# A change to a kernel

A Trainium2 kernel in raw Bass. Each change is traced through the code before it is run; then its result is given, and at the end why.

## The inputs

From the reference program:

~~~python
D_MODEL = 1024
BATCH = 1
SEQ = 256
DEPTH = 2
GRID_W = 64
CTX_LEN = 256
N_BRANCH = 3
BRANCH_W = 1024
Q_BLOCK = 128
EPS = 1e-6
ROPE_BASE = 10000.0
NEG_INF = -1e30
MLA_HEADS = 8
MLA_NOPE = 64
MLA_ROPE = 32
MLA_V = 128
MLA_Q_RANK = 384
MLA_KV_RANK = 256
DIFF_HEADS = 8
DIFF_HD = 64
DIFF_V = 2 * DIFF_HD
SWA_HEADS = 16
SWA_KV_HEADS = 4
SWA_GROUP = SWA_HEADS // SWA_KV_HEADS
SWA_HD = 64
WINDOW = 128
IN_SPLITS = (MLA_Q_RANK, MLA_KV_RANK, MLA_ROPE,
             DIFF_HEADS * 2 * DIFF_HD, DIFF_HEADS * 2 * DIFF_HD, DIFF_HEADS * DIFF_V,
             SWA_HEADS * SWA_HD, SWA_KV_HEADS * SWA_HD, SWA_KV_HEADS * SWA_HD,
             N_BRANCH * BRANCH_W, N_BRANCH * D_MODEL)
D_IN = sum(IN_SPLITS)
DEPTH_2 = 4
N_MIXERS = 3
CHUNK = 128
A_WIDTH = 2 * D_MODEL
A_GROUPS = 8
A_GROUP_DIM = A_WIDTH // A_GROUPS
HEAD_DIM = 128
B_HEADS = D_MODEL // HEAD_DIM
B_PATTERNS = ((128, 1), (512, 4), (2048, 16))
N_B_GROUPS = len(B_PATTERNS)
B_WIDTH = B_HEADS * HEAD_DIM
def setup_inputs(seed=0):
    out = dict(first_inputs(seed))
    for name, value in second_inputs(seed + 1).items():
        if name != "x":
            out[name + "_2"] = value
    return out
def setup_inputs(seed=0):
    import zlib
    import numpy as np
    out = dict(_drawn_inputs(seed))
    spreads = {}
    factors = {'b_mod': 3.304,
     'norm_g': 3.666,
     'mla_q_norm': 8.0,
     'mla_kv_norm': 8.0,
     'diff_subln': 6.383,
     'swa_sink': 8.0,
     'b_q_gain_2': 5.345,
     'b_k_gain_2': 6.35}
    for name, (base, spread) in spreads.items():
        noise = np.random.default_rng([zlib.crc32(name.encode()), seed]).standard_normal(out[name].shape)
        drawn = base * np.exp(spread * noise) if base else spread * noise
        out[name] = __import__('jax').numpy.asarray(drawn.astype(out[name].dtype))
    for name, factor in factors.items():
        out[name] = (out[name] * factor).astype(out[name].dtype)
    return out
~~~

## The kernel

This version passes the check below. Parts that the changes do not touch are left out, as marked.

~~~python
import math
from contextlib import ExitStack
import concourse.bass as bass
import numpy as np
from concourse import mybir
F32 = mybir.dt.float32
F32R = mybir.dt.float32r
ALU = mybir.AluOpType
ACT = mybir.ActivationFunctionType
AX_X = mybir.AxisListType.X
P = 128
D = 1024
KD = D // P
CTX_TILES = (0, 1)
LAT_TILES = (2, 3)
ALL_TILES = CTX_TILES + LAT_TILES
# ... lines 17 to 26 left out
NBG = 3
POOLS = (2, 4, 8, 16)
# ... lines 29 to 34 stand in the diff
FIRST = 2
B_LAG = 3
# ... lines 37 to 41 left out
VEC = {}
# ... lines 43 to 45 left out
    VEC[_name] = _at
    _at += _rows
NVEC = _at
# ... lines 49 to 52 left out
class Signals:
    def __init__(self, nc, ctx, known):
        self.nc, self.ctx, self.known = nc, ctx, known
        self.sems, self.count, self.seen = {}, {}, {}
    def sem(self, name):
        if name not in self.sems:
            self.sems[name] = self.ctx.enter_context(self.nc.semaphore(name))
        return self.sems[name]
    def up(self, name, key=None):
        self.count[name] = self.count.get(name, 0) + 1
        self.seen[name, key] = (name, self.count[name])
        return self.sem(name), 1
    def same(self, name, key, other):
# ... lines 66 to 68 left out
    def at(self, name, key=None):
        if not self.known:
            return self.sem(name), 1
        other, value = self.known[name, key]
        if other == "emptied":
            return self.emptied(value)
        return self.sem(other), value
# ... lines 76 to 81 left out
    def filled(self, key):
        b, n = self.bank(key)
        return self.sem(f"bank{b}_filled"), n
    def emptied(self, key):
        b, n = self.bank(key)
        return self.sem(f"bank{b}_emptied"), n
    def empties(self, key):
        return self.sem(f"bank{self.bank(key)[0]}_emptied"), 1
class Unit:
    def __init__(self, kind, key, tiles, left, src, rows, col, width, **more):
        self.kind, self.key, self.tiles, self.left, self.width = kind, key, tiles, left, width
        kt = rows // P
        self.chunks = [(src, k, min(KT, kt - k), col, width) for k in range(0, kt, KT)]
        self.kt = kt
        self.more = more
        self.at = []
        self.riders = []
        self.pfirst = self.plast = None
def plan():
    steps, chunks, to_split = [], [], []
    def modulation_unit(l, j):
        return Unit("mod", ("mod", l, j), (0,), ("cond",), ("w_mod", l), D, 512 * j, 512)
# ... lines 104 to 106 left out
    def place(u):
        u.pfirst = len(to_split)
        for n, chunk in enumerate(u.chunks):
            u.at.append(len(chunks))
            if u.kind != "mod":
                to_split.append(len(chunks))
            chunks.append(chunk)
            if u.key in CARRIERS and n % 2:
                sums, m = riding.pop(0)
                sums.at.append(len(chunks))
                u.riders.append((n, sums, m))
# ... lines 118 to 154 stand in the diff
        gemm("mla_c", ("qc", l), qt, ("h", l), w_in, D, OFF_QC, QR, off=0)
        steps.append(("mla_norm", l, "q", qt))
# ... lines 157 to 296 left out
C_PART = {"q": ("qc", slice(0, QR), 0), "kv": ("kvc", slice(QR, QR + KVR), 4)}
# ... lines 298 to 303 left out
    return CTX_TILES if t in CTX_TILES else ALL_TILES
# ... lines 305 to 310 left out
def program(nc, dram, out, known):
    ctx = ExitStack()
    with ctx:
        S = Signals(nc, ctx, known)
        steps, chunks, to_split = plan()
        units = [s[1] for s in steps if s[0] == "gemm"]
        top = [(nc.sbuf_base + 63) // 64 * 64]
        def place(name, shape, dt=F32, at=None):
            size = 4 * int(np.prod(shape[1:]))
            where = top[0] if at is None else at
            if at is None:
                top[0] += (size + 31) // 32 * 32
            return nc.alloc_sbuf_tensor_at(name, shape, dt, offset=where)
        X_AT = top[0]
        X = place("x", [P, 4, D])
        H_AT = top[0]
        HH = place("h_high", [P, KD, 512], F32R)
        HL = place("h_low", [P, KD, 512], F32R)
        RAW = place("w_raw", [P, RAW_SLOTS, KT, 512])
        WH_AT = top[0]
        WH = place("w_high_part", [P, PART_SLOTS, KT, 512], F32R)
        WL = place("w_low_part", [P, PART_SLOTS, KT, 512], F32R)
        MORE = place("w_raw_more", [P, 2 * PART_SLOTS, KT, 512], at=WH_AT)
        STG = place("stage", [P, 3072])
        PTS = place("probs_turned", [P, 1536])
        MODROW = PTS[:, 1024:1280]
        RT = place("rope_tmp", [P, 512])
        R = top[0]
# ... lines 339 to 357 left out
        MC = place("mla_c", [P, 4, QR + KVR + ROT], at=R + 3 * K16 + 20480)
        CH = place("c_high", [P, 5, 512], F32R, at=R + 3 * K16)
        CL = place("c_low", [P, 5, 512], F32R, at=R + 3 * K16 + 10240)
        XN = place("x_normed", [P, 4, D], at=R + 3 * K16)
# ... lines 362 to 369 left out
        JUNK = place("squares_junk", [P, 2, D], at=R)
        U = place("a_u", [P, 2, 2048], at=R)
        VV = place("a_v", [P, 2, 2048], at=R + K16)
        WIDEH = place("wide_high", [P, 16, 256], F32R, at=R + 2 * K16)
# ... lines 374 to 377 left out
        QTB = place("b_q_turned", [P, NBG, BH, 256], at=R)
        KTB = place("b_k_turned", [P, NBG, BH, 256], at=R + 24576)
# ... lines 380 to 390 left out
        CSM = place("rope_mla", [P, 2, 2, 32])
        CSB = place("rope_b", [P, 2, 2, 32])
        SMASK = place("tril", [P, 1, P])
        VCOL = place("vec_cols", [P, NVEC])
        VCOL2 = place("vec2_cols", [P, NVEC2])
        CCOL = place("cond_cols", [P, 2 * KD])
        COND = place("cond", [P, KD, 2])
        SIGC = place("cond_sigmoid", [P, KD, 2])
        UNUSED = place("table_results", [P, 32])
        MODV = place("mod_cols", [P, 2, 24, 2])
        HA = place("h_scale", [P, 2, KD, 2])
# ... lines 402 to 408 left out
        NM = place("neg_max", [P, 8, 2])
# ... lines 410 to 415 left out
        STAT = place("stats", [P, 3, 32])
# ... lines 417 to 421 left out
        POOL = {"wide": (0, 1, 2, 3), "turn": (4, 5), "out": (6, 7), "turn4": (4, 5, 6, 7)}
# ... lines 423 to 430 left out
        def spare(n):
            return STG[:, 2048 + 512 * (n % 2):2560 + 512 * (n % 2)]
        def ps(key):
            return banks[S.bank(key)[0]]
# ... lines 435 to 448 left out
        before_norm = {before[1].key for before, step in zip(busy, busy[1:]) if before[0] == "gemm" and
                       step[0] in ("norm", "mla_norm")}
        def turns_inside(u):
# ... lines 452 to 465 stand in the diff
            if n >= 4:
# ... lines 467 to 520 left out
        def parted(u, t):
            l, cols = u.key[1], slice(P * t, P * t + P)
# ... lines 523 to 537 left out
        @block.sync
        def _(sp):
# ... lines 540 to 547 stand in the diff
                raw, (landed, _) = landing(c)
                sp.dma_start(raw[:, 0:kt, 0:width], chunk_src(c)).then_inc(landed, 16)
# ... lines 550 to 561 stand in the diff
                    sp.wait_ge(*S.at("x_updated", (5, t, j)))
                sp.dma_start(out[0, P * (t - 2):P * (t - 2) + P, :], X[:, t, :]).then_inc(S.sem("stored"), 16)
            sp.wait_ge(S.sem("stored"), 32)
        @block.gpsimd
        def _(pool):
            nc.gpsimd.memset(ONES[:, :], 1.0).then_inc(*S.up("ones"))
            def load(dst, src, name):
                pool.dma_start(dst, src).then_inc(S.sem(name), 16)
            def rows(name, src, at, count, which):
                load(ROWS[at:at + count, which, :], src, "rows_landed")
            def mix_maps(l, qt):
# ... lines 573 to 578 left out
                for n, (t, h) in enumerate(todo):
# ... lines 580 to 584 left out
                    nc.gpsimd.tensor_tensor(p0, p0, p1, ALU.add).then_inc(*S.up("maps_mixed", (l, t, h)))
# ... lines 586 to 599 left out
            rows("c_scale", dram["c_scale_2"].rearrange("l (k p) -> (l k) p", p=P), VEC2["c_scale"], 16, 1)
            rows("b_q", dram["b_q_gain_2"].rearrange("l g p -> (l g) p"), VEC2["b_q"], 3, 1)
# ... lines 602 to 609 stand in the diff
                    load(LAMV[:, l, n, :], dram[name][l:l + 1, :].to_broadcast([P, 64]), "small_landed")
                load(SINK[:, l, :], dram["swa_sink"][l:l + 1, :].to_broadcast([P, SH]), "small_landed")
# ... lines 612 to 616 left out
            for m in range(2):
                pool.wait_ge(*S.filled(("s", 0, 1, ALL_TILES[-1], DH - 1, m)))
            pool.wait_ge(S.sem("acc_saved"), 16)
            load(ACC[:, :, :].rearrange("p t d -> p (t d)"), acc_spill, "acc_back")
            load_window(0, ALL_TILES)
            for h in (SH - 2, SH - 1):
                pool.wait_ge(*S.filled(("s", 0, 2, ALL_TILES[-1], h, 0)))
# ... lines 624 to 639 left out
            pool.wait_ge(*S.filled(("turn", "acc", 1, KD - 1)))
# ... lines 641 to 647 left out
            load(MT[:, :, 256:384], dram["k_pool"][:, P:256, P:256].rearrange("g p n -> p g n"), "pool_landed")
            load_spatial(1)
# ... lines 650 to 656 stand in the diff
            uses = [0] * 8
            waited = set()
            late = []
# ... lines 660 to 671 left out
            def once(event):
                sem, value = event
                if (str(sem), value) not in waited:
                    waited.add((str(sem), value))
                    pe.wait_ge(sem, value)
            def turn_late(n, pieces):
                for piece in pieces:
                    late.append((n, piece))
# ... lines 680 to 692 stand in the diff
                        turn(*late.pop(0)[1])
                    if u.more.get("head") and n == 1:
# ... lines 695 to 706 left out
                    pe.wait_ge(*S.at("w_low", c))
                    slot = part_of[c] % PART_SLOTS
                    for t in u.tiles:
# ... lines 710 to 725 left out
                        elif t == u.tiles[-1]:
                            mm.then_inc(*S.up("w_used", c))
                if turned and not turns_inside(u):
                    turn_qk(turned)
            def ride(u, n, pool="out"):
                c = u.at[n]
                k0 = u.chunks[n][1]
# ... lines 733 to 740 stand in the diff
                last = n == len(u.chunks) - 1
                for kk in range(KT):
                    for half in range(2):
                        a = 32 * (2 * kk + half)
                        mm = pe.matmul(banks[b][a:a + 2, 0:256], COND[:, k0 + kk, :],
                                       raw[:, kk, 256 * half:256 * half + 256], start=(n == 0), stop=last)
                if last:
                    mm.then_inc(*fills(b))
                    S.same("w_used", c, f"bank{b}_filled")
                else:
                    mm.then_inc(*S.up("w_used", c))
            def turn(key, parts, pool="turn", after=()):
                for event in after:
                    once(S.at(*event))
                b = take(pool, key)
                for src, col in parts:
                    p, m = src.shape
                    mm = pe.transpose(banks[b][0:m, col:col + p], src, IDENT[0:p, 0:p])
                mm.then_inc(*fills(b))
            def vectors():
                pe.wait_ge(S.sem("rows_landed"), 16 * 11)
                turn(("vec", 0), [(ROWS[0:NVEC, 0, :], 0)])
                turn(("vec", 1), [(ROWS[0:NVEC2, 1, :], 0)])
            def condition():
                pe.wait_ge(S.sem("cond_landed"), 32)
                pe.wait_ge(S.sem("ident_landed"), 16)
                turn("cond", [(ROWS[0:2 * KD, 2, :], 0)])
            def small():
                pass
# ... lines 770 to 777 stand in the diff
                b = take("turn", ("turn", "mod", l, j))
# ... lines 779 to 783 left out
            def select(l, j, pool):
                once(S.emptied((("mod", l, j), 0)))
                once(S.at("selection"))
                b = take(pool, ("turn", "mod", l, j))
                for f in range(4):
                    mm = pe.matmul(banks[b][:, 2 * f:2 * f + 2], MODROW[0:98, P * (f % 2):P * (f % 2) + P],
                                   SEL[0:98, f // 2, :], start=True, stop=True)
# ... lines 791 to 801 stand in the diff
                                for kk in (k, k + 1) for t in LAT_TILES], "turn4",
                               [("x_updated", (1 + i, t, half))
                                for t in LAT_TILES]) for k in (4 * half, 4 * half + 2)])
            def mla_norm(l, part, tiles):
                pass
            def turn_c(l, part, tiles):
                turn_late(3 if part == "kv" else 0,
                          [(("turn", "c", l, k), [(MC[:, t, P * k:P * k + P], P * t) for t in tiles], "turn4",
                            [("c_normed", (l, part))]) for k in C_PIECES[part]])
            def turn_qk(u):
                width, pieces = qk_parts(u)
# ... lines 813 to 997 left out
            def turn_b():
                pieces = [(("turn", "by", k // 2),
# ... lines 1000 to 1004 left out
            def c_pool(q):
                pe.wait_ge(S.sem("pool_landed"), 32)
# ... lines 1007 to 1016 left out
                    mm.then_inc(*fills(b))
# ... lines 1018 to 1024 stand in the diff
                        gate_diagonals=gate_diagonals, gates=gates, final_norm=final_norm, mask_spatial=mask_spatial,
# ... lines 1026 to 1030 left out
        def _(act):
            prepared = [0]
            spares = [0]
# ... lines 1034 to 1036 left out
            def load_table(func):
                n = tables[0]
                tables[0] += 1
                nc.scalar.activation(UNUSED[:, n:n + 1], IDENT[:, 0:1], func)
            def link(ins):
                ins.then_inc(*S.up("scalar_step"))
                act.wait_ge(*S.nth("scalar_step", S.count["scalar_step"]))
            def prepare(upto):
                while prepared[0] < min(upto, len(to_split)):
                    n = prepared[0]
                    c = to_split[n]
# ... lines 1048 to 1054 stand in the diff
            def take_spare():
                n = spares[0]
                spares[0] += 1
                if n >= 2:
                    act.wait_ge(*S.nth("spare_read", n - 1))
                return spare(n)
            def gemm(u, turned):
                if turned and turns_inside(u):
                    prepare(u.plast + PART_SLOTS - 1)
# ... lines 1064 to 1072 stand in the diff
                    take_out(u, t)
                    if turned:
# ... lines 1075 to 1095 left out
            def take_out(u, t):
                w = u.width
                for key in ((u.key, t),):
                    src = ps(key)
                    if u.kind == "update":
                        l, j = u.more["l"], u.more["j"]
                        cols = slice(512 * j, 512 * j + 512)
# ... lines 1103 to 1105 left out
                        last = nc.scalar.activation(JUNK4[:, t, cols], X[:, t, cols], ACT.Square,
# ... lines 1107 to 1170 left out
                    elif u.kind == "b_qk":
                        n = stage_no[key]
                        st = stage(n)
                        for h in range(4):
                            last = nc.scalar.activation(st[:, P * h:P * h + P], src[:, P * h:P * h + P], ACT.Square,
# ... lines 1176 to 1196 left out
            def vectors():
                for n, (dst, rows) in enumerate(((VCOL, NVEC), (VCOL2, NVEC2))):
                    act.wait_ge(*S.filled(("vec", n)))
                    nc.scalar.copy(dst[:, :], ps(("vec", n))[:, 0:rows]).then_inc(*S.empties(("vec", n)))
# ... lines 1201 to 1205 left out
            def small():
                act.wait_ge(*S.at("lam_sums"))
                link(nc.scalar.activation(LAMS[:, :, :], LAMS[:, :, :], ACT.Exp))
                S.same("lam_exp", None, "scalar_step")
            def modulation(l, j):
# ... lines 1211 to 1221 stand in the diff
                    else:
                        for j in range(2):
                            act.wait_ge(*S.at("x_updated", (l - 1, t, j)))
                    last = nc.scalar.activation(JUNK[:, t - 2, :], X[:, t, :], ACT.Square, accum_out=STAT[:, 0, t:t + 1])
                if l > 1:
                    last.then_inc(*S.up("squares", l))
                act.wait_ge(*S.at("variance", l))
                a, b = tiles[0], tiles[-1] + 1
                nc.scalar.activation(STAT[:, 1, a:b], STAT[:, 1, a:b], ACT.Sqrt).then_inc(*S.up("deviation", l))
                if l < 2:
                    act.wait_ge(*S.at("x_inverse", l))
                    for half in range(2):
                        cols = slice(512 * half, 512 * half + 512)
                        for t in CTX_TILES:
                            nc.scalar.activation(XN[:, t, cols], X[:, t, cols], ACT.Copy,
# ... lines 1237 to 1244 stand in the diff
                    dst = take_spare()
                    if k % 2 == 0:
                        act.wait_ge(*S.filled(key))
                        for s in range(2):
                            last = nc.scalar.activation(dst[:, 256 * s:256 * s + 256],
                                                        ps(key)[:, 256 * s:256 * s + 256], ACT.Identity,
                                                        scale=HA[:, l, k, s:s + 1], bias=MODV[:, l, k, s:s + 1])
# ... lines 1252 to 1257 stand in the diff
                    ins = nc.scalar.activation(dst, src, ACT.Copy)
                else:
                    ins = nc.scalar.activation(dst, src, ACT.Identity, scale=scale)
                ins.then_inc(*S.up("turned_high", key))
            def turn_h2(i, half):
                for k in (4 * half, 4 * half + 2):
                    key = ("turn", "h2", i, k // 2)
                    act.wait_ge(*S.filled(key))
                    for q in range(2):
                        col = VEC["gain2"] + KD * i + k + q
                        last = nc.scalar.activation(HH[:, k + q, 0:256], ps(key)[:, 256 * q:256 * q + 256],
                                                    ACT.Identity, scale=VCOL[:, col:col + 1])
                    last.then_inc(*S.up("turned_high", key))
                if half:
                    prepare(by_key[first_unit[i]].pfirst + 2 + PART_SLOTS)
            def mla_norm(l, part, tiles):
                unit, cols, at = C_PART[part]
                load_table(ACT.Sqrt)
                for t in tiles:
                    act.wait_ge(*S.emptied(((unit, l), t)))
                    last = nc.scalar.activation(PTS[:, cols], MC[:, t, cols], ACT.Square,
# ... lines 1279 to 1282 left out
                nc.scalar.activation(STAT[:, 1, at + tiles[0]:at + 4], STAT[:, 1, at + tiles[0]:at + 4],
                                     ACT.Sqrt).then_inc(*S.up("c_deviation", (l, part)))
            def turn_c(l, part, tiles):
# ... lines 1286 to 1291 left out
            def turn_qk(u):
                for n in range(len(u.tiles)):
                    turn_piece(u, n)
            def turn_piece(u, n):
                width, pieces = qk_parts(u)
# ... lines 1297 to 1412 left out
            def turn_wide(i, q):
                for h in range(2):
                    k = 4 * q + 2 * h
                    key = ("turn", "wide", i, k // 2)
                    if i == 2:
                        act.wait_ge(*S.filled(key))
                        for n in range(2):
                            col = VEC2["c_scale"] + k + n
                            last = nc.scalar.activation(WIDEH[:, k + n, :], ps(key)[:, 256 * n:256 * n + 256],
# ... lines 1422 to 1456 left out
            def store():
# ... lines 1458 to 1464 stand in the diff
                        gate_diagonals=gate_diagonals, gates=gates, final_norm=final_norm, mask_spatial=mask_spatial,
# ... lines 1466 to 1470 left out
        def _(dve):
            v = nc.vector
            prepared = [0]
            spares = [0]
            by_key = {u.key: u for u in units}
            modulated = set()
            carried = {sums.at[m] - 1: (sums.at[m], sums, m) for u in units for _, sums, m in u.riders}
            def link(ins):
                ins.then_inc(*S.up("vector_step"))
                dve.wait_ge(*S.nth("vector_step", S.count["vector_step"]))
            def prepare(upto):
                while prepared[0] < min(upto, len(to_split)):
                    c = to_split[prepared[0]]
                    _, _, kt, _, width = chunks[c]
                    dve.wait_ge(*S.at("w_high", c))
# ... lines 1486 to 1492 stand in the diff
                    if c in carried:
                        add_modulation(*carried[c])
            def add_modulation(c, sums, m):
# ... lines 1496 to 1498 left out
                if m == 0:
                    dve.wait_ge(*S.at("cond"))
                    for r in (0, 1):
                        if (l, j) in SUMMED[4 * r:4 * r + 2]:
                            dve.wait_ge(*S.at("pt_used", (0, r, len(items(0, r, ALL_TILES)) - 1)))
                    if SUMMED.index((l, j)) > 1:
                        dve.wait_ge(*S.filled(("turn", "mod") + SUMMED[SUMMED.index((l, j)) - 2]))
                sides = summed_sides(l, j)
                for kk in range(KT):
                    k = KT * m + kk
                    for s in sides:
                        part, scale = mod_sums(l, j)[:, s, :], COND[:, k, s:s + 1]
# ... lines 1511 to 1685 left out
            def rope_in_place(x, n, width, cos, sin, key):
# ... lines 1687 to 1695 left out
                v.tensor_tensor(x, turned, scaled, ALU.add).then_inc(*S.up("staged", key))
                dve.wait_ge(*S.at("staged", key))
            def vectors():
# ... lines 1699 to 1701 left out
                gain = VCOL[:, VEC["gain2"]:VEC["gain2"] + KD]
# ... lines 1703 to 1709 stand in the diff
                for half in range(2):
# ... lines 1711 to 1714 left out
                src = CCOL[:, :].rearrange("p (s k) -> p k s", s=2)
# ... lines 1716 to 1721 stand in the diff
                for l in range(2):
# ... lines 1723 to 1726 left out
                    link(v.tensor_scalar(VCOL[:, c:c + 1], VCOL[:, c:c + 1], 1.0 - lam_init, None, ALU.mult))
                link(v.tensor_scalar(NSINK[:, :, :], SINK[:, :, :], -1.0, None, ALU.mult))
# ... lines 1729 to 1734 stand in the diff
                bias = VCOL[:, f:f + 4].unsqueeze(2).to_broadcast([P, 4, 2])
                cols = MODV[:, l, 4 * j:4 * j + 4, :]
                v.tensor_tensor(cols[:, :, sides], ps(key)[:, 0:8].rearrange("p (f s) -> p f s", s=2)[:, :, sides],
# ... lines 1738 to 1750 stand in the diff
                if l in (1, "final"):
                    link(v.tensor_tensor(STAT[:, 0, a:b], STAT[:, 0, a:b], STAT[:, 0, 4 + a:4 + b], ALU.add))
                v.tensor_scalar(STAT[:, 1, a:b], STAT[:, 0, a:b], 1.0 / D, EPS, ALU.mult,
                                ALU.add).then_inc(*S.up("variance", l))
# ... lines 1755 to 1757 left out
            def norm(l, tiles):
                deviation(l, tiles)
                if l < 2:
                    for half in range(2):
                        cols = slice(512 * half, 512 * half + 512)
                        for t in LAT_TILES:
                            v.tensor_scalar(XN[:, t, cols], X[:, t, cols], STAT[:, 2, t:t + 1], None,
                                            ALU.mult).then_inc(*S.up("normed", (l, t, half)))
# ... lines 1766 to 1772 left out
            def turn_h(l, half):
                if half == 0:
                    return
                def affine(k):
                    key = ("turn", "h", l, k)
                    n = spares[0] + k
                    if n >= 2 and k >= 2:
                        dve.wait_ge(*S.at("spare_read", ("turn", "h", l, k - 2)))
                    dve.wait_ge(*S.filled(key))
                    for s in range(2):
                        ins = v.tensor_scalar(spare(n)[:, 256 * s:256 * s + 256], ps(key)[:, 256 * s:256 * s + 256],
                                              HA[:, l, k, s:s + 1], MODV[:, l, k, s:s + 1], ALU.mult, ALU.add)
                    ins.then_inc(*S.empties(key))
# ... lines 1786 to 1793 stand in the diff
                                    ALU.subtract).then_inc(*S.up("spare_read", key))
# ... lines 1795 to 1800 stand in the diff
                    dve.wait_ge(*S.at("turned_high", key))
# ... lines 1802 to 1809 left out
            def mla_norm(l, part, tiles):
                _, cols, at = C_PART[part]
                a, b = at + tiles[0], at + 4
                dve.wait_ge(*S.at("c_squares", (l, part)))
                v.tensor_scalar(STAT[:, 1, a:b], STAT[:, 0, a:b], 1.0 / (cols.stop - cols.start), EPS, ALU.mult,
                                ALU.add).then_inc(*S.up("c_variance", (l, part)))
                dve.wait_ge(*S.at("c_deviation", (l, part)))
                link(v.reciprocal(STAT[:, 2, a:b], STAT[:, 1, a:b]))
                for t in tiles:
                    ins = v.tensor_scalar(MC[:, t, cols], MC[:, t, cols], STAT[:, 2, at + t:at + t + 1], None, ALU.mult)
                ins.then_inc(*S.up("c_normed", (l, part)))
# ... lines 1821 to 1827 stand in the diff
                    x = MC[:, t:t + 1, QR + KVR:]
                    link(rope(KR[:, t:t + 1, :], x, 1, ROT, CSM[:, 0, t - 2, :], CSM[:, 1, t - 2, :]))
                S.same("k_rot", l, "vector_step")
            def turn_c(l, part, tiles):
# ... lines 1832 to 1838 left out
            def turn_qk(u):
                for n in range(len(u.tiles)):
                    turn_piece(u, n)
            def turn_piece(u, n):
# ... lines 1843 to 1857 left out
                if u.kind in ("rope", "swa_k"):
                    for t in u.tiles[n:n + 1]:
                        key = ("turn", u.key, t)
                        hi, lo, scale = parted(u, t)
# ... lines 1862 to 2102 left out
                    low(key, WIDEL[:, k:k + 2, :], ps(key)[:, :].rearrange("p (k c) -> p k c", k=2),
                        WIDEH[:, k:k + 2, :])
# ... lines 2105 to 2111 stand in the diff
                        gate_diagonals=gate_diagonals, gates=gates, final_norm=final_norm, mask_spatial=mask_spatial,
# ... lines 2113 to 2161 left out
        dram = {name[3:-5]: nc.dram_tensor(name, a.shape, F32, kind="ExternalInput").ap() for name, a in arrays.items()}
# ... lines 2163 to 2168 left out
~~~

## The check

Each version is built for the chip and then run in the instruction-level simulator with its race detector on. The run must end, and the outputs must be finite and agree with the reference within bounds. A version can fail by a data race, a semaphore race, a deadlock, NaN or inf, wrong values, a read of memory that it has not written, or a refusal by the build. The simulator fills memory that was never written with NaN and refuses most reads of bytes that still belong to an earlier tile.

## Change 1, to the kernel above

~~~diff
--- before.py
+++ after.py
@@ -29,6 +29,7 @@
 RAW_SLOTS = 5
 PART_SLOTS = 4
 KT = 2
+FIRST_LANDING = (7, 11, 8, 12, 5, 9, 6, 10, 0, 1, 2, 3, 4, 8, 12, 11, 0, 1, 2, 3, 4)
 LAG = 3
 PV_LAG = LAG + 2
 PT_SLOTS = 3
@@ -118,37 +119,34 @@
                 chunks.append(sums.chunks[m])
         u.plast = len(to_split) - 1
         steps.append(("gemm", u, None))
-        modulation_due()
         if u.riders and u.riders[-1][2] == len(u.riders[-1][1].chunks) - 1:
             steps.append(("modulation",) + u.riders[-1][1].key[1:])
         return u
     def with_turn(before):
         n = max(n for n, step in enumerate(steps) if step[0] == "gemm")
         steps[n] = ("gemm", steps[n][1], before)
-    owed = []
-    def modulation_due():
-        while owed:
-            steps.append(("modulation",) + owed.pop(0))
-    def mod(l, j):
-        place(modulation_unit(l, j))
-        owed.append((l, j))
     steps.append(("condition",))
     steps.append(("norm", 0, ALL_TILES))
     for l in (0, 1):
         qt = ALL_TILES if l == 0 else LAT_TILES
         w_in = ("w_in", l)
         if l == 0:
-            mod(0, 0)
+            place(modulation_unit(0, 0))
             steps.append(("vectors",))
-            mod(0, 1)
-            mod(0, 2)
-            steps.append(("turn_h", l, 0))
-            mod(0, 3)
-            modulation_due()
+            place(modulation_unit(0, 2))
+            steps.append(("modulation", 0, 0))
+            steps.append(("modulation", 0, 2))
+            steps.append(("split_h", (0, 1)))
+            place(modulation_unit(0, 1))
+            steps.append(("split_h", (2, 3)))
+            place(modulation_unit(0, 3))
+            steps.append(("modulation", 0, 1))
+            steps.append(("modulation", 0, 3))
+            steps.append(("split_h", (4, 5, 6, 7)))
         else:
             steps.append(("norm", l, ALL_TILES))
             steps.append(("turn_h", l, 0))
-        steps.append(("turn_h", l, 1))
+            steps.append(("turn_h", l, 1))
         gemm("mla_c", ("kvc", l), ALL_TILES, ("h", l), w_in, D, OFF_KV, KVR + ROT, off=QR)
         steps.append(("mla_norm", l, "kv", ALL_TILES))
         steps.append(("turn_c", l, "kv", ALL_TILES))
@@ -452,14 +450,18 @@
             return len(u.chunks) >= 4
         part_of = {c: n for n, c in enumerate(to_split)}
         summed = {sums.at[m] for u in units for _, sums, m in u.riders}
-        extra = RAW_SLOTS + 2 * PART_SLOTS
+        first = len(FIRST_LANDING)
+        landed_in = list(FIRST_LANDING) + [(c - first) % RAW_SLOTS for c in range(first, len(chunks))]
+        def landed_before(c):
+            same = [b for b in range(max(0, c - first), c) if landed_in[b] == landed_in[c]]
+            return same[-1] if same else None
+        last_in_part = [max(c for c in range(first) if landed_in[c] == RAW_SLOTS + n) for n in range(2 * PART_SLOTS)]
         def landing(c):
-            if c < RAW_SLOTS:
-                return RAW[:, c], (S.sem(f"w_landed{c}"), 16)
-            if c < extra:
-                return MORE[:, c - RAW_SLOTS], (S.sem(f"more_landed{c - RAW_SLOTS}"), 16)
-            n = (c - extra) % RAW_SLOTS
-            return RAW[:, n], (S.sem(f"w_landed{n}"), 16 * ((c - extra) // RAW_SLOTS + 2))
+            n = landed_in[c]
+            times = landed_in[:c + 1].count(n)
+            if n < RAW_SLOTS:
+                return RAW[:, n], (S.sem(f"w_landed{n}"), 16 * times)
+            return MORE[:, n - RAW_SLOTS], (S.sem(f"more_landed{n - RAW_SLOTS}"), 16 * times)
         first_unit = {0: ("av", 0, 0), 1: ("bqk", 0, 0, 0), 2: ("cx", 0), 3: ("av", 3, 0)}
         def stage_free(eng, key):
             n = stage_no[key]
@@ -540,8 +542,8 @@
             def rows(name, src, at, count, which):
                 sp.dma_start(ROWS[at:at + count, which, :], src).then_inc(S.sem("cond_landed"), 16)
             def weights(c):
-                if c >= extra:
-                    before = c - RAW_SLOTS if c >= extra + RAW_SLOTS else c - extra
+                before = landed_before(c)
+                if before is not None:
                     sp.wait_ge(*S.at("w_low" if before in part_of else "mod_added" if before in summed else "w_used",
                                      before))
                 _, _, kt, _, width = chunks[c]
@@ -550,12 +552,10 @@
             rows("c_ctx", dram["c_ctx"].rearrange("(k p) -> k p", p=P), 0, KD, 2)
             rows("c", dram["c"].rearrange("a (k p) -> (a k) p", p=P), KD, KD, 2)
             sp.dma_start(IDENT[:, :], dram["k_ident"]).then_inc(S.sem("ident_landed"), 16)
-            for c in range(RAW_SLOTS):
-                weights(c)
             for t in ALL_TILES:
                 x = dram["ctx"] if t in CTX_TILES else dram["x"]
                 sp.dma_start(X[:, t, :], x[0, P * (t % 2):P * (t % 2) + P, :]).then_inc(S.sem(f"x{t}_landed"), 16)
-            for c in range(RAW_SLOTS, len(chunks)):
+            for c in range(len(chunks)):
                 weights(c)
             for t in LAT_TILES:
                 for j in range(2):
@@ -602,8 +602,10 @@
             rows("b_k", dram["b_k_gain_2"].rearrange("l g p -> (l g) p"), VEC2["b_k"], 3, 1)
             pool.wait_ge(*S.at("w_low", to_split[1]))
             for n in range(2):
+                load(CSM[:, n, :, :], dram["k_rope_mla"][n].rearrange("(t p) f -> p t f", p=P), "rope_mla_landed")
+            pool.wait_ge(*S.at("w_low", to_split[9]))
+            for n in range(2):
                 load(CSH[:, n, :, :], dram["k_rope_hd"][n].rearrange("(t p) f -> p t f", p=P), "tables_landed")
-                load(CSM[:, n, :, :], dram["k_rope_mla"][n].rearrange("(t p) f -> p t f", p=P), "tables_landed")
                 load(CSB[:, n, :, :], dram["k_rope_b"][n].rearrange("(t p) f -> p t f", p=P), "tables_landed")
             for l in range(2):
                 for n, name in enumerate(("diff_lq1", "diff_lk1", "diff_lq2", "diff_lk2")):
@@ -650,7 +652,7 @@
             pool.wait_ge(*S.filled(("turn", "pool", 7)))
             load_gain(1)
             pool.wait_ge(S.sem("small_landed"), 16 * 10)
-            pool.wait_ge(S.sem("tables_landed"), 16 * 6)
+            pool.wait_ge(S.sem("tables_landed"), 16 * 4)
         @block.tensor
         def _(pe):
             turns = {p: 0 for p in POOL}
@@ -680,13 +682,18 @@
             def gemm(u, turned):
                 open_banks = {}
                 if u.kind == "mod":
-                    l, j = u.key[1:]
+                    j = u.key[2]
                     for n in range(len(u.chunks)):
-                        while late and late[0][0] <= n:
-                            turn(*late.pop(0)[1])
-                        if n == 1 and j:
-                            select(l, j - 1, "wide")
-                        ride(u, n, "wide")
+                        if (j, n) == (2, 1):
+                            select(0, 0, "wide")
+                        if (j, n) == (3, 2):
+                            select(0, 1, "wide")
+                        for k in {(2, 2): (0,), (2, 3): (1,), (1, 3): (2,), (3, 0): (3,)}.get((j, n), ()):
+                            turn(*h_piece(0, k, "turn"))
+                        ride(u, n, "out" if j % 2 else "wide")
+                    if j == 3:
+                        for k in (4, 5):
+                            turn(*h_piece(0, k, "turn"))
                     return
                 for n, (src, k0, kt, col, width) in enumerate(u.chunks):
                     while late and late[0][0] <= n:
@@ -733,8 +740,7 @@
                 raw, landed = landing(c)
                 pe.wait_ge(*landed)
                 once(left_ready(u.left, k0))
-                if pool == "wide":
-                    once(S.at("banks_cleared"))
+                once(S.at("banks_cleared"))
                 if n == 0:
                     rider_bank[0] = take(pool, (u.key, 0))
                 b = rider_bank[0]
@@ -770,8 +776,11 @@
             def modulation(l, j):
                 if l or j > 3:
                     sum_up(l, j)
-                elif j > 2:
+                elif j > 1:
                     select(l, j, "wide")
+                    if j == 3:
+                        for k in (6, 7):
+                            turn(*h_piece(0, k, "out"))
             def sum_up(l, j):
                 pe.wait_ge(*S.at("mod_summed", (l, j)))
                 once(S.at("ones"))
@@ -791,11 +800,13 @@
                 mm.then_inc(*fills(b))
             def norm(l, tiles):
                 pass
+            def h_piece(l, k, pool="turn4"):
+                return (("turn", "h", l, k), [(XN[:, t, P * k:P * k + P], P * t) for t in ALL_TILES], pool,
+                        [("normed_ctx" if t in CTX_TILES else "normed", (l, t, k // 4)) for t in ALL_TILES])
             def turn_h(l, half):
-                pieces = [(("turn", "h", l, k), [(XN[:, t, P * k:P * k + P], P * t) for t in ALL_TILES], "turn4",
-                           [("normed_ctx" if t in CTX_TILES else "normed", (l, t, k // 4)) for t in ALL_TILES])
-                          for k in range(KD)]
-                turn_late(half, pieces[4 * half:4 * half + 4])
+                turn_late(half, [h_piece(l, k) for k in range(4 * half, 4 * half + 4)])
+            def split_h(which):
+                pass
             def turn_h2(i, half):
                 turn_late(1 if half else 2, [(("turn", "h2", i, k // 2),
                                [(X[:, t, P * kk:P * kk + P], 256 * (kk - k) + P * (t - 2))
@@ -1018,7 +1029,8 @@
             def store():
                 pass
             todo = dict(gemm=gemm, vectors=vectors, condition=condition, modulation=modulation, norm=norm, small=small,
-                        turn_h=turn_h, turn_h2=turn_h2, mla_norm=mla_norm, turn_c=turn_c, turn_qk=turn_qk,
+                        turn_h=turn_h, split_h=split_h, turn_h2=turn_h2, mla_norm=mla_norm, turn_c=turn_c,
+                        turn_qk=turn_qk,
                         attend_first=attend_first, attend=attend, head_norm=head_norm, turn_y=turn_y,
                         head_squares=head_squares,
                         turn_acc=turn_acc, b_first=b_first,
@@ -1048,7 +1060,7 @@
                     _, _, kt, _, width = chunks[c]
                     raw, landed = landing(c)
                     act.wait_ge(*landed)
-                    act.wait_ge(*S.at("w_used", to_split[n - PART_SLOTS] if n >= PART_SLOTS else RAW_SLOTS + n))
+                    act.wait_ge(*S.at("w_used", to_split[n - PART_SLOTS] if n >= PART_SLOTS else last_in_part[n]))
                     nc.scalar.activation(WH[:, n % PART_SLOTS, 0:kt, 0:width], raw[:, 0:kt, 0:width],
                                          ACT.Copy).then_inc(*S.up("w_high", c))
                     prepared[0] += 1
@@ -1064,9 +1076,11 @@
                     turn_qk(turned)
                     turned = None
                 if u.kind == "mod":
+                    if u.key[2] == 3:
+                        prepare(1)
                     take_modulation(u.key)
-                    if u.key == ("mod", 0, 3):
-                        prepare(1)
+                    if u.key[2] == 3:
+                        prepare(2)
                     return
                 prepare(u.plast + PART_SLOTS)
                 for n, t in enumerate(u.tiles):
@@ -1211,11 +1225,11 @@
                 pass
             def norm(l, tiles):
                 if l == 0:
+                    load_table(ACT.Sqrt)
                     for t in tiles:
                         act.wait_ge(S.sem(f"x{t}_landed"), 16)
                         last = nc.scalar.activation(XN[:, t, :], X[:, t, :], ACT.Square, accum_out=STAT[:, 0, t:t + 1])
                     last.then_inc(*S.up("squares", 0))
-                    load_table(ACT.Sqrt)
                 for t in tiles if l > 1 else ():
                     if l == 2:
                         act.wait_ge(*S.at("x_final", (t, 1)))
@@ -1237,8 +1251,6 @@
                                                  scale=STAT[:, 2, t:t + 1]).then_inc(*S.up("normed_ctx", (l, t, half)))
             def turn_h(l, half):
                 for k in range(KD) if half else ():
-                    if l == 0 and k == 2:
-                        prepare(PART_SLOTS)
                     key = ("turn", "h", l, k)
                     if k == 0:
                         act.wait_ge(*S.at("h_affine", l))
@@ -1252,6 +1264,27 @@
                         last.then_inc(*S.empties(key))
                     act.wait_ge(*S.emptied(key))
                     nc.scalar.activation(HH[:, k, :], dst, ACT.Copy).then_inc(*S.up("turned_high", key))
+            def split_h(which):
+                for k in which:
+                    key = ("turn", "h", 0, k)
+                    if k % 4 == 0:
+                        act.wait_ge(*S.at("h_affine", (0, k // 4)))
+                    dst = take_spare()
+                    if k % 4 != 2:
+                        act.wait_ge(*S.filled(key))
+                        for s in range(2):
+                            cols = slice(256 * s, 256 * s + 256)
+                            last = nc.scalar.activation(dst[:, cols] if k % 2 else HH[:, k, cols], ps(key)[:, cols],
+                                                        ACT.Identity, scale=HA[:, 0, k, s:s + 1],
+                                                        bias=MODV[:, 0, k, s:s + 1])
+                        if k % 4 == 0:
+                            last.then_inc(*S.up("turned_high", key))
+                            continue
+                        last.then_inc(*S.empties(key))
+                    act.wait_ge(*S.emptied(key))
+                    nc.scalar.activation(HH[:, k, :], dst, ACT.Copy).then_inc(*S.up("turned_high", key))
+                    if k > 4:
+                        prepare(k - 3)
             def high(key, dst, src, scale=None):
                 act.wait_ge(*S.filled(key))
                 if scale is None:
@@ -1458,7 +1491,8 @@
                 pass
             by_key = {u.key: u for u in units}
             todo = dict(gemm=gemm, vectors=vectors, condition=condition, modulation=modulation, norm=norm, small=small,
-                        turn_h=turn_h, turn_h2=turn_h2, mla_norm=mla_norm, turn_c=turn_c, turn_qk=turn_qk,
+                        turn_h=turn_h, split_h=split_h, turn_h2=turn_h2, mla_norm=mla_norm, turn_c=turn_c,
+                        turn_qk=turn_qk,
                         attend_first=attend_first, attend=attend, head_norm=head_norm, turn_y=turn_y,
                         head_squares=head_squares,
                         turn_acc=turn_acc, b_first=b_first,
@@ -1486,7 +1520,7 @@
                     s = prepared[0] % PART_SLOTS
                     raw, _ = landing(c)
                     if prepared[0] < PART_SLOTS:
-                        dve.wait_ge(*S.at("w_used", RAW_SLOTS + PART_SLOTS + prepared[0]))
+                        dve.wait_ge(*S.at("w_used", last_in_part[PART_SLOTS + prepared[0]]))
                     v.tensor_tensor(WL[:, s, 0:kt, 0:width], raw[:, 0:kt, 0:width],
                                     WH[:, s, 0:kt, 0:width].bitcast(F32), ALU.subtract).then_inc(*S.up("w_low", c))
                     prepared[0] += 1
@@ -1703,7 +1737,7 @@
                 v.tensor_tensor(gain, gain, VCOL[:, VEC["final_norm"]:VEC["final_norm"] + KD],
                                 ALU.mult).then_inc(*S.up("final_gain"))
             def condition():
-                for b in POOL["wide"]:
+                for b in (POOL["wide"][0], POOL["wide"][2]) + POOL["out"]:
                     ins = v.memset(banks[b][:, :], 0.0)
                 ins.then_inc(*S.up("banks_cleared"))
                 dve.wait_ge(S.sem("ident_landed"), 16)
@@ -1716,6 +1750,7 @@
                 v.tensor_tensor(COND[:, :, :], src, SIGC[:, :, :], ALU.mult).then_inc(*S.up("cond"))
             def small():
                 dve.wait_ge(S.sem("small_landed"), 16 * 10)
+                dve.wait_ge(S.sem("tables_landed"), 16 * 4)
                 link(v.tensor_tensor(LAMP[:, :, :, :], LAMV[:, :, 0::2, :], LAMV[:, :, 1::2, :], ALU.mult))
                 v.tensor_reduce(LAMS[:, :, :], LAMP[:, :, :, :], AX_X, ALU.add).then_inc(*S.up("lam_sums"))
                 dve.wait_ge(*S.at("lam_exp"))
@@ -1729,6 +1764,8 @@
                 S.same("small_ready", None, "vector_step")
             def modulation(l, j):
                 key = ("turn", "mod", l, j)
+                if (l, j) == (0, 3):
+                    prepare(1)
                 dve.wait_ge(*S.filled(key))
                 f = VEC["b_mod"] + 24 * l + 4 * j
                 sides = slice(summed_sides(l, j)[0], 2)
@@ -1738,13 +1775,18 @@
                                 bias[:, :, sides], ALU.add).then_inc(*S.empties(key))
                 dve.wait_ge(*S.emptied(key))
                 modulated.add((l, j))
-                if all((l, q) in modulated for q in range(4)) and ("h", l) not in modulated:
+                for half in range(2) if l == 0 else ():
+                    if j == half + 2:
+                        a = VEC["norm_g"] + 4 * half
+                        g = VCOL[:, a:a + 4].unsqueeze(2).to_broadcast([P, 4, 2])
+                        v.scalar_tensor_tensor(out=HA[:, 0, 4 * half:4 * half + 4, :],
+                                               in0=MODV[:, 0, KD + 4 * half:KD + 4 * half + 4, :], scalar=1.0, in1=g,
+                                               op0=ALU.add, op1=ALU.mult).then_inc(*S.up("h_affine", (0, half)))
+                if l and all((l, q) in modulated for q in range(4)) and ("h", l) not in modulated:
                     modulated.add(("h", l))
                     g = VCOL[:, VEC["norm_g"] + KD * l:VEC["norm_g"] + KD * l + KD].unsqueeze(2).to_broadcast([P, KD, 2])
                     v.scalar_tensor_tensor(out=HA[:, l, :, :], in0=MODV[:, l, KD:2 * KD, :], scalar=1.0, in1=g,
                                            op0=ALU.add, op1=ALU.mult).then_inc(*S.up("h_affine", l))
-                if (l, j) == (0, 3):
-                    prepare(1)
             def deviation(l, tiles):
                 a, b = tiles[0], tiles[-1] + 1
                 dve.wait_ge(*S.at("squares", l))
@@ -1786,8 +1828,6 @@
                 dve.wait_ge(*S.at("h_affine", l))
                 affine(1)
                 for k in range(KD):
-                    if l == 0 and k == 2:
-                        prepare(PART_SLOTS)
                     key = ("turn", "h", l, k)
                     dve.wait_ge(*S.at("turned_high", key))
                     v.tensor_tensor(HL[:, k, :], spare(spares[0] + k), HH[:, k, :].bitcast(F32),
@@ -1795,6 +1835,33 @@
                     if k % 2 and k + 2 < KD:
                         affine(k + 2)
                 spares[0] += KD
+            def split_h(which):
+                def affine(k):
+                    key = ("turn", "h", 0, k)
+                    dst = spare(spares[0] + k - which[0])
+                    if k >= 2:
+                        dve.wait_ge(*S.at("spare_read", ("turn", "h", 0, k - 2)))
+                    dve.wait_ge(*S.filled(key))
+                    if k % 4 == 0:
+                        dve.wait_ge(*S.at("turned_high", key))
+                    for s in range(2):
+                        ins = v.tensor_scalar(dst[:, 256 * s:256 * s + 256], ps(key)[:, 256 * s:256 * s + 256],
+                                              HA[:, 0, k, s:s + 1], MODV[:, 0, k, s:s + 1], ALU.mult, ALU.add)
+                    ins.then_inc(*S.empties(key))
+                if which[0] % 4 == 0:
+                    dve.wait_ge(*S.at("h_affine", (0, which[0] // 4)))
+                for k in which:
+                    key = ("turn", "h", 0, k)
+                    if k % 2 == 0:
+                        affine(k)
+                    if k % 4 == 0:
+                        dve.wait_ge(*S.emptied(key))
+                    dve.wait_ge(*S.at("turned_high", key))
+                    v.tensor_tensor(HL[:, k, :], spare(spares[0] + k - which[0]), HH[:, k, :].bitcast(F32),
+                                    ALU.subtract).then_inc(*S.up("spare_read", key))
+                    if k > 3:
+                        prepare(k - 2 if k < 6 else k - 3)
+                spares[0] += len(which)
             def turn_h2(i, half):
                 for k in (4 * half, 4 * half + 2):
                     key = ("turn", "h2", i, k // 2)
@@ -1821,7 +1888,7 @@
                 if part == "q":
                     return
                 if l == 0:
-                    dve.wait_ge(S.sem("tables_landed"), 16 * 6)
+                    dve.wait_ge(S.sem("rope_mla_landed"), 32)
                 for t in CTX_TILES:
                     v.tensor_copy(KR[:, t, :], MC[:, t, QR + KVR:])
                 for t in LAT_TILES:
@@ -2105,7 +2172,8 @@
             def store():
                 pass
             todo = dict(gemm=gemm, vectors=vectors, condition=condition, modulation=modulation, norm=norm, small=small,
-                        turn_h=turn_h, turn_h2=turn_h2, mla_norm=mla_norm, turn_c=turn_c, turn_qk=turn_qk,
+                        turn_h=turn_h, split_h=split_h, turn_h2=turn_h2, mla_norm=mla_norm, turn_c=turn_c,
+                        turn_qk=turn_qk,
                         attend_first=attend_first, attend=attend, head_norm=head_norm, turn_y=turn_y,
                         head_squares=head_squares,
                         turn_acc=turn_acc, b_first=b_first,
~~~

### Trace

1. Diff in order.
 - `FIRST_LANDING`: 21 landing slots, where 0-4 are RAW and 5-12 are MORE (WH 0-3, then WL 0-3).
 - `plan`: layer 0 modulation runs in order 0, 2, 1, 3, with `split_h` steps in place of `turn_h`.
 - `landing`, `landed_before`, `last_in_part`: semaphores `w_landed{n}`, `more_landed{n}`.
 - Sync queue: the X loads now precede all weights.
 - Pool queue: CSM signals `rope_mla_landed`; CSH and CSB signal `tables_landed`, total 64.
 - PE `gemm`, `ride`, `modulation`, `h_piece`: banks from "wide", "out", "turn".
 - ACT: the `prepare` wait, the mod 3 prepares, an earlier Sqrt table load, and `split_h` (HH, spares, `turned_high`, `w_high`).
 - DVE: the `prepare` wait, the memset of banks 0, 2, 6, 7, the `tables_landed` wait in `small`, HA by halves, and `split_h` (HL, `spare_read`, `w_low`).

2. Chunks. Each mod unit has 1024 rows, so kt = 8 and four chunks. Unit 0 holds chunks 0-3, unit 2 holds 4-7, unit 1 holds 8-11, unit 3 holds 12-15. None enters `to_split`, so `to_split[0]` is 16, and the four-chunk kvc unit gives 16, 17, 18, 19. Landings: 0→7, 1→11, 2→8, 3→12, 4→5, 5→9, 6→6, 7→10, 8-12→0-4, 13→8, 14→12, 15→11, 16-20→0-4.

3. Is a slot overwritten before its last reader? Chunk 13 finds 2 as `same[-1]`, 14 finds 3, 15 finds 1, 16 finds 8, and 20 finds 12, each waiting on `w_used`. Chunk 21 takes slot (21-21)%5 = 0; its range 0..20 holds 8 and 16, and the last is 16, so it waits for `w_low` of 16. A later chunk finds c-5. The landing count is 16 times the uses so far, for example 32 for chunk 13 on `more_landed3`. This closes.

4. Are WH and WL free when first written? `last_in_part` works out to [4, 6, 0, 13, 5, 7, 15, 14]. ACT index 0 waits for `w_used` 4, index 3 for 13; DVE index 2 waits for 15, index 3 for 14. Slot 8 held chunks 2 and 13, and 13 already waited for 2. The waits cover every earlier landing. Closed.

5. Rope tables. CSM is loaded twice on `rope_mla_landed`, 32 in all, and `mla_norm` waits for 32. Two CSH and two CSB loads give 64, matching `16 * 4`. The pool queue waits for `w_low` of `to_split[9]` before those loads. The consumer wait is in `small`, whose place in the step list is in left-out lines; whether it precedes each table reader cannot be checked from the print.

6. Cleared banks. `condition` now clears `POOL["wide"][0]`, `POOL["wide"][2]` and 6, 7. A ride writes only rows 0-1, 32-33, 64-65 and 96-97 of its bank, while `select` multiplies `MODROW[0:98, ...]`, so the rows between must be finite. In "wide", unit 0 takes first and unit 2 takes second at n == 0; `select(0, 0, "wide")` comes third, at n == 1. If `take` goes round the pool in order, unit 2 rides on bank 1, which nobody cleared. The lines of `take` and of `take_modulation` are left out, so this stays a likely NaN rather than a proved one.

7. PE turns for `h`. Pieces 0 and 1 go at unit 2 n = 2, 3; piece 2 at unit 1 n = 3; piece 3 at unit 3 n = 0; 4 and 5 after unit 3; 6 and 7 on "out" after `select(0, 3)`. Does piece 2 wait for a bank that cannot empty? It needs an earlier "turn" bank emptied by `split_h((0, 1))`, which needs `h_affine` (0, 0). DVE raises that in modulation (0, 2), whose select PE issued before unit 1. Pieces 4 and 5 need 2 and 3 emptied, done in `split_h((2, 3))` ahead of unit 3's work on ACT and DVE. Pieces 6 and 7 need the rides of units 1 and 3 evacuated, which ACT does without them. Closed.

8. Prepares up to the last `split_h`. ACT in unit 3 runs `prepare(1)`, then `take_modulation`, then `prepare(2)`: `w_high` exists for chunks 16 and 17, and `prepared[0]` is 2. DVE runs `prepare(1)` at the head of modulation (0, 3), waiting for `w_high` of 16, which ACT issues before its `take_modulation`. No cycle there; DVE's counter is 1.

9. `split_h((4, 5, 6, 7))` on both engines.
 - ACT k=4: waits `h_affine` (0, 1) and the filled bank, writes HH, raises `turned_high`, and takes `continue`.
 - DVE k=4: `affine(4)`, subtract, then `prepare(k - 2)` = `prepare(2)`, waiting for `w_high` of 17, already issued.
 - ACT k=5: raises `empties` and `turned_high`, then `prepare(k - 3)` = `prepare(2)`, which does nothing.
 - DVE k=5: waits `turned_high` 5, subtracts, then `prepare(k - 2 if k < 6 else k - 3)` = `prepare(3)`. Index 2 is chunk 18, and the line `dve.wait_ge(*S.at("w_high", c))` waits for its high part.

10. Who issues `w_high` of 18? ACT's counter is 2, so the next call above 2 is `prepare(k - 3)` at k=6, equal to `prepare(3)`. Before reaching it, ACT at k=6 has k % 4 == 2, skips the branch that reads PSUM, and executes `act.wait_ge(*S.emptied(key))` for ("turn", "h", 0, 6). Its only increment is `ins.then_inc(*S.empties(key))` inside DVE's `affine(6)`.

11. Is `affine(6)` issued before DVE's wait for chunk 18? It is called under `if k % 2 == 0: affine(k)` in the k=6 trip, after the k=5 trip has finished with `prepare(3)`. No look-ahead exists here; the old `affine(k + 2)` call is only in `turn_h`. DVE therefore waits for ACT's `w_high` of 18, and ACT waits for DVE's emptying of piece 6. Each wait stands ahead of the other's increment in a FIFO engine's program; the Trainium skill's PSUM page gives ScalarE and VectorE queues as strict FIFO, so neither increment can be pulled forward.

12. Could an earlier printed call have advanced ACT to 3? ACT's `vectors` and `norm` contain no prepare in the printed parts, and the old `prepare(PART_SLOTS)` at k == 2 of `turn_h` is removed and applied to layer 0 only. The next gemm's `prepare(u.plast + PART_SLOTS)` comes after `split_h`. Could the bank 6 threshold be met by another increment? `emptied` asks for this key's own ordinal on that bank, and later users of the bank come after it. Neither escape exists.

13. Other neighbours. ACT's spares: at k=6 n = 6, needing the fifth `spare_read`, raised by DVE after piece 4, so this wait passes and the emptied wait is the one that holds. The new `scalar_tensor_tensor` reads MODV of units 2 and 3 after `dve.wait_ge(*S.emptied(key))`; operands and shapes [P, 4, 2] agree.

14. Ranking. The cycle between DVE's `prepare(3)` at k=5 and ACT's emptied wait at k=6 is on every schedule and sits before the first layer's first projection can finish. The uncleared bank 1 comes earlier in time but rests on unprinted lines. The forecast is that the run stops with ACT and DVE waiting for each other, PE and the sync queue stalling behind them.

Verdict before the run: it deadlocks (chance of passing: 3 in 100).

### Result

The version read memory that it had not written, or went out of bounds.

~~~text
RuntimeError: Attempt to read data for psum tensor bank1 (id: 2) accessed memory that's partially uninitialized
~~~

## Trying a fix

Step 6 found it: `bank1` is the second bank of "wide", likely unit 2's ride bank, while `condition` clears 0, 2, 6 and 7. The memset must cover 0, 1, 6 and 7. Steps 9 to 11 hold too, so DVE's `prepare(3)` moves behind `affine(6)`.

~~~diff
--- before.py
+++ after.py
@@ -1738,5 +1738,5 @@
                                 ALU.mult).then_inc(*S.up("final_gain"))
             def condition():
-                for b in (POOL["wide"][0], POOL["wide"][2]) + POOL["out"]:
+                for b in POOL["wide"][0:2] + POOL["out"]:
                     ins = v.memset(banks[b][:, :], 0.0)
                 ins.then_inc(*S.up("banks_cleared"))
@@ -1861,5 +1861,5 @@
                                     ALU.subtract).then_inc(*S.up("spare_read", key))
                     if k > 3:
-                        prepare(k - 2 if k < 6 else k - 3)
+                        prepare(k - 2 if k < 5 else k - 3)
                 spares[0] += len(which)
             def turn_h2(i, half):
~~~

Both rides in "wide" now find rows between their outputs zeroed; the selects in banks 2 and 3 write the eight columns that are read. DVE asks for 2, 2, 3 and 4 parts at k = 4 to 7, and ACT can issue each beforehand. Every `w_low` is still issued in order. The risk lies in unprinted lines: the order inside `take_modulation`, and the delayed tables against the place of `small` and its readers. A pass is more likely than not. Chance of passing: 72 in 100.

The patched version passed the check.

The run confirms that the two edits together pass; neither was tested alone, and the patched version was not run on a chip. The clear mends `bank1`, though its place as unit 2's bank rests on the left-out `take`. The second hunk gives up only DVE's asking for chunk 18 at k = 5 and keeps the new order of steps. Calling `prepare(3)` on ACT at k = 5 would be another place (not run).

## Why change 1 failed

The check refuses a read of PSUM that nothing has written, so each bank that carries a ride has to be cleared over the rows between the ride's two-row outputs. Before the change `for b in POOL["wide"]` cleared all four wide banks, and the four modulation units that `plan` placed in layer 0 rode in that pool. Change 1 clears banks 0, 2, 6 and 7, while unit 2 takes the second bank of "wide", bank 1, if the left-out `take` goes round in order. The read that the check refused is most likely the evacuation in `take_modulation`, which is also left out.

The second fault breaks another rule: two FIFO engines must not each wait for an increment that the other issues only after its own wait. The old `turn_h` kept to it: ACT called `prepare(PART_SLOTS)` at the head of its trip k = 2, before that trip's waits on DVE, and DVE had issued `affine(1)`, which ACT's trip k = 1 needs, before its own call.

A chip does not refuse the read. The Trainium skill's PSUM page says that data persists from the previous kernel and that a fresh process reads 0.0. Stale finite rows would vanish if the unprinted `SEL` is zero there, while stale NaN or inf would spread through the sum (not run). Harm is therefore unclear.

The trace in hindsight. Step 14 ranked the faults wrongly. It admitted that the uncleared bank "comes earlier in time", yet put the deadlock first because step 6 rested on unprinted lines. The printed `turns = {p: 0 for p in POOL}` holds one count per pool, and `MODROW[0:98, ...]` beside two-row writes shows the gap. Step 6 also expected NaN, though the check refuses a read of unwritten PSUM before any value spreads.

Steps 9 to 12 hold on the printed lines, but no run showed that deadlock: the first stopped at the bank, and the patched version has both edits. There `prepare(k - 2 if k < 5 else k - 3)` gives 2, 2, 3, 4 for k = 4 to 7, so DVE runs `affine(6)` before it asks for chunk 18.

To carry over. When a change reorders the users of a rotating PSUM pool or alters which banks the memset clears, number each take in issue order and match every sparsely written bank against the cleared list. Of several faults, forecast the one that every schedule reaches first; here ACT takes out unit 2 before it comes to `split_h((4, 5, 6, 7))` in its own program.
